# A change to a kernel

A Trainium2 kernel in raw Bass. Each change is traced through the code before it is run; then its result is given, and at the end why.

## The inputs

From the reference program:

~~~python
D_MODEL = 1024
BATCH = 1
SEQ = 512
DEPTH = 1
NSA_HEADS = 8
NSA_KV_GROUPS = 2
NSA_HEAD_DIM = 64
CMP_LEN = 32
CMP_STRIDE = 16
CMP_HIDDEN = 256
SEL_BLOCK = 64
SEL_TOPK = 16
WINDOW = 512
MLA_HEADS = 8
MLA_NOPE = 64
MLA_ROPE = 32
MLA_V = 64
MLA_Q_RANK = 384
MLA_KV_RANK = 256
ROPE_THETA = 10000.0
D_FF = 4 * D_MODEL
Q_BLOCK = 128
EPS = 1e-6
FORCE_BONUS = 1000.0
NSA_HG = NSA_HEADS // NSA_KV_GROUPS
NSA_Q_DIM = NSA_HEADS * NSA_HEAD_DIM
NSA_KV_DIM = NSA_KV_GROUPS * NSA_HEAD_DIM
IN_SPLITS = (NSA_Q_DIM, NSA_KV_DIM, NSA_KV_DIM, NSA_KV_DIM, NSA_KV_DIM, NSA_KV_DIM, NSA_KV_DIM,
             3 * NSA_HEADS, MLA_Q_RANK, MLA_KV_RANK, MLA_ROPE, D_MODEL, D_MODEL)
IN_DIM = sum(IN_SPLITS)
CHUNK = 64
HEAD_SIZE = 64
D_RWKV = D_MODEL
N_RWKV_HEADS = D_RWKV // HEAD_SIZE
D_CONV = D_MODEL
CONV_WIDTH = 31
D_DECAY_LORA = 64
D_AAA_LORA = 64
D_GATE_LORA = 128
D_FF_2 = 4 * D_MODEL
N_BRANCHES = 2
RMS_EPS = 1e-6
LN_EPS = 1e-5
GN_EPS = 64e-5
DECAY_OFFSET = 0.5
def setup_inputs(seed=0):
    out = dict(first_inputs(seed))
    for name, value in second_inputs(seed + 1).items():
        if name != "x":
            out[name + "_2"] = value
    return out
def setup_inputs(seed=0):
    import zlib
    import numpy as np
    out = dict(_drawn_inputs(seed))
    spreads = {}
    factors = {'b_ada': 2.791,
     'g_mix': 4.188,
     'pe_ck': 8.0,
     'pe_cv': 5.324,
     'g_cq': 8.0,
     'g_ckv': 7.805,
     'b_gate_2': 3.369,
     'aaa_a0_2': 3.689,
     'k_k_2': 28.258,
     'ln_x_g_2': 3.965,
     'ln_x_b_2': 8.0,
     'conv_b_2': 4.483,
     'conv_ln_g_2': 3.225,
     'conv_ln_b_2': 8.0,
     'norm_ff_g_2': 3.212}
    for name, (base, spread) in spreads.items():
        noise = np.random.default_rng([zlib.crc32(name.encode()), seed]).standard_normal(out[name].shape)
        drawn = base * np.exp(spread * noise) if base else spread * noise
        out[name] = __import__('jax').numpy.asarray(drawn.astype(out[name].dtype))
    for name, factor in factors.items():
        out[name] = (out[name] * factor).astype(out[name].dtype)
    return out
~~~

## The kernel

This version passes the check below. Parts that the changes do not touch are left out, as marked.

~~~python
from contextlib import ExitStack
import numpy as np
import concourse.bass as bass
from concourse import mybir
F32 = mybir.dt.float32
F32R = mybir.dt.float32r
ACT = mybir.ActivationFunctionType
ALU = mybir.AluOpType
AXIS = mybir.AxisListType.X
P = 128
S = 512
D = 1024
KT = D // P
TT = S // P
DFF = 4 * D
NCH = DFF // D
H, G, DH = 8, 2, 64
HG = H // G
CL, CS, CHID = 32, 16, 256
NC = S // CS - CL // CS + 1
LP = CL * DH // P
MH, NOPE, ROPE, MV = 8, 64, 32, 64
DQK = NOPE + ROPE
QR, KVR = 384, 256
EPS = 1e-6
BIG = 1e30
SLOPES = [2.0 ** (-8.0 * h / H) for h in range(1, H + 1)]
RH, RN = 16, 64
CH = 64
NCK = S // CH
LEVELS = 5
CONV = 31
LORA = 64
LN_EPS, GN_EPS = 1e-5, 64e-5
DECAY = float(np.exp(np.float32(-0.5)))
NBANK = 7
OBANK = 7
NRAW, NHL = 4, 2
RAW_FIRST, RAW_CK = 7, 6
EARLY = 3
def vec_columns():
    names = [("c", 8), ("b_ada", 48), ("g_mix", 8), ("g_cq", 3), ("g_ckv", 2), ("g_mlp", 8), ("g_final", 8),
             ("pe_ck", LP), ("pe_cv", LP), ("w_ck2", 256), ("w_cv2", 128), ("norm_mix_g_2", 8), ("b_gate_2", 16), ("mu_rkv_2", 24),
             ("mu_lora_2", 24), ("decay_w0_2", 8), ("aaa_a0_2", 8), ("k_k_2", 8), ("k_a_2", 8), ("r_k_2", 8), ("ln_x_g_2", 8),
             ("ln_x_b_2", 8), ("conv_w_2", CONV * 8), ("conv_b_2", 8), ("conv_ln_g_2", 8), ("conv_ln_b_2", 8),
             ("norm_ff_g_2", 8), ("norm_final_g_2", 8)]
    at, n = {}, 0
    for name, w in names:
        at[name] = n
        n += w
    return at, n
VEC, NVEC = vec_columns()
AHEAD = [("z", 11), ("z", 4), ("z", 12), ("z", 5), ("z", 13), ("z", 14), ("z", 15)]
FRONT = [("z", 10), ("bkv", 0), ("z", 7), ("bkv", 1), ("ck", 0, 0), ("ss", "cq"), ("ck", 0, 1), ("z", 9), ("root", "cq"), ("ck", 0, 2), ("ck", 0, 3),
         ("z", 6), ("norm", "cq"), ("ck", 1, 0), ("ck", 1, 1), ("ck", 1, 2), ("z", 8), ("kc",), ("ck", 1, 3), ("gt",), ("vt", 0), ("vt", 1),
         ("ss", "ckv"), ("z", 0), ("root", "ckv"), ("vc",), ("norm", "ckv")]
INSIDE = [("z", 1), ("z", 2), ("z", 3)]
Q_PARTS = {2 * TT * i + q: (f, 2 * q, 2 * q + 2) for i, f in enumerate(INSIDE) for q in range(4)}
CK_PARTS = LP // 4
Z_LATE = [f for f in FRONT if f[0] == "z"] + INSIDE
def ada_beside(f):
    n = Z_LATE.index(f)
    return [("ada", 2, n)] if n < KT else []
def begun(m):
    return min(m + 2, len(AHEAD))
# ... lines 66 to 85 left out
def mlp_order():
    order = [(1, 0)]
    for c in range(1, NCH):
        order += [(1, c), (2, c - 1)]
    return order + [(2, NCH - 1)]
def mlp_blocks(n):
    out = []
    for half, c in mlp_order():
        for m in range(KT):
            out += [("split", (f"fc{half}", n, c, m))] + ([("raw", ("ada", 5, m))] if (n, half, c) == (1, 1, 0) else [])
    return out
def parts(what, n):
    return [("part", what, KT * i // n, KT * (i + 1) // n) for i in range(n)]
def tile_ahead(j):
    k, r, v, g = (parts(what, 4) for what in (("rkv", j, 1), ("rkv", j, 0), ("rkv", j, 2), ("glu", j, 1)))
    return (k + [("lw2", j)] + r[:2] + [("mix", j, 1), ("scan", j)] + r[2:] + [("la2", j)] + v[:2] + [("mix", j, 0), ("kk", j)]
            + v[2:3] + [("lg2", j)] + v[3:] + [("kkss", j)] + g[:1] + [("mix", j, 2)] + g[1:2] + [("kkb", j)] + g[2:3] + [("bonus", j)]
            + g[3:] + [("at", j)])
def first_tile():
    v, g1, g0 = (parts(what, 1) for what in (("rkv", 0, 2), ("glu", 0, 1), ("glu", 0, 0)))
    k, r = parts(("rkv", 0, 1), KT), parts(("rkv", 0, 0), KT)
    normed = [("norm2", i) for i in range(KT)]
    last0, own0, last1, own1 = (parts(("lora", i, half), 1) for i in range(2) for half in (1, 0))
    return ([("scale", 0, 1)] + k[:-1] + r[:1] + k[-1:] + r[1:4] + [("factor", 1)] + normed[:2] + [("mix", 0, 1)] + normed[2:5] + r[4:]
            + normed[5:] + [("factor", 0), ("mix", 0, 0), ("scale", 0, 0)] + last0 + [("scale", 1, 1)] + own0
            + [("xn", 0), ("scale", 1, 0), ("hidden", 0)] + last1 + [("xput", 0)] + [("lw2", 0), ("la2", 0)] + own1 + [("scan", 0), ("hidden", 1), ("kk", 0)]
            + v + [("lg2", 0), ("kkss", 0), ("mix", 0, 2)] + g1 + [("kkb", 0)] + g0 + [("bonus", 0), ("at", 0), ("re", 0)])
# ... lines 113 to 117 left out
        def slot(taps):
            got = [ahead.pop(0)] if ahead else []
            while ahead and ahead[0][0] != "part":
                got.append(ahead.pop(0))
            return got + [("conv", j, taps)]
# ... lines 123 to 151 left out
GATES_IN = 5
POOL_F = 6
KK_EPS = 1e-12
RKV_SLOT = {1: 0, 0: 1, 2: 0}
IN_BANKS = ("lw2", "la2", "lg2", "kkss", "bonus", "tok", "mb", "mk", "inv", "akv", "ip", "iy", "tav", "rr", "pt", "qq", "st", "gnm", "gnv", "kkb", "gnb")
BLOCKS = weight_blocks()
BLOCK_AT = {what: b for b, (_, what) in enumerate(BLOCKS)}
def raw_slots():
    slot, turn, before = [], [], []
# ... lines 161 to 173 left out
RAW_SLOT, RAW_TURN, RAW_BEFORE = raw_slots()
SPLIT_AT = {}
# ... lines 176 to 178 left out
SPLITS = list(SPLIT_AT)
def place(s):
    return s if s < len(AHEAD) else (s - len(AHEAD)) % NHL
def place_before(s):
    return s - NHL if s >= len(AHEAD) + NHL else s - len(AHEAD)
NSA_UNITS = [(2 * m + i, qt, br) for m in range(H // 2) for qt in range(TT) for br in (1, 2) for i in range(2)]
PAIR_STEPS = 2 * TT
MLA_UNITS = [(2 * m + i, qt, None) for m in range(MH // 2) for qt in range(TT) for i in range(2)]
UNITS = {"nsa": NSA_UNITS, "mla": MLA_UNITS}
TOGETHER = {"nsa": 2, "mla": 2}
LAGS = {"nsa": (3, 4), "mla": (3, 4)}
PROBS = {tag: TOGETHER[tag] * (lag_t + 1) for tag, (lag_t, _) in LAGS.items()}
TURNED = {tag: TOGETHER[tag] * (lag_o - lag_t + 1) for tag, (lag_t, lag_o) in LAGS.items()}
# ... lines 192 to 194 left out
    both = lambda i: list(range(n * i, n * i + n))
# ... lines 196 to 208 left out
def attention_order(tag):
    for kind, us in attention_steps(tag):
        if kind == "Q" or kind[0] == "C":
            yield kind, us
            continue
        for u in us:
            yield kind, u
def attention_banks(tag):
    for kind, u in attention_order(tag):
        if kind == "Q" and u[2] == KT:
            yield u[0]
        elif kind in ("S", "PT"):
            yield kind, tag, u
        elif kind in ("CS", "CT"):
            yield from ((kind, tag, u, i) for i in range(2))
def bank_order():
    out = [("ss", "mix"), ("rb", "mix")] + AHEAD
    for f in FRONT:
        if f[0] == "ck":
            if f[2] == CK_PARTS - 1:
                out += [("ckh", f[1], ht) for ht in range(2)]
        elif f[0] not in ("bkv", "root"):
            out.append(("rb", f[1]) if f[0] == "norm" else f)
    out += list(attention_banks("nsa")) + [("ada", 2)]
    out += [("uq", h) for h in range(MH)] + [("uk", i) for i in range(MH // 2)] + [("uv", t) for t in range(TT)]
    out += list(attention_banks("mla"))
    out += [("gate", m) for m in range(9)] + [("ada", 3)] + [("gate", m) for m in range(9, 16)]
    for m in range(KT):
        out += [("on", m), ("om", m)] + ([("ada", 4)] if m == 0 else [])
    out += [("wo", m) for m in range(KT)]
    out += [("ss", "mlp"), ("rb", "mlp")]
    for half, c in mlp_order():
        for m in range(KT):
            out += [(f"fc{half}", 1, c, m)] + ([("ada", 5)] if (half, c, m) == (1, 1, 0) else [])
    out += [("ss", "final"), ("ss", "mix2")]
    for f in rwkv_order():
        if f[0] == "part" and f[3] == KT:
            if f[1] == ("rkv", 0, 0):
                out += [("rb", "mix2"), ("rb", "final")]
            out.append(f[1])
        elif f[0] in IN_BANKS:
            out.append(f)
    pr = [("pr", m) for m in range(KT)]
    out += [("convmean",)] + pr[:2] + [("ss", "conv"), pr[2], ("rb", "conv")] + pr[3:] + [("pc", m) for m in range(KT)]
    out += [("wo2", m) for m in range(KT)]
    second = [(f"fc{half}", 2, c, m) for half, c in mlp_order() for m in range(KT)]
    out += [("ss", "ff2"), second[0], ("rb", "ff2")] + second[1:]
    return out + [("ss", "final2"), ("rb", "final2")]
BANK_ORDER = bank_order()
FILL = {name: n for n, name in enumerate(BANK_ORDER)}
def bank_places():
    bank, turn, used, at = {}, {}, [0] * NBANK, [0] * 6
# ... lines 261 to 277 left out
        bank[name], turn[name] = b, used[b]
        used[b] += 1
    return bank, turn
BANK, TURN = bank_places()
LAST_BESIDE = [name for name in BANK_ORDER[:FILL["CS", "nsa", 0, 0]] if BANK[name] == NBANK - 1][-1]
def obank(pair):
    return OBANK - pair % 2
BLOCK_LAST = {}
# ... lines 286 to 288 left out
NORMS = [("mix", KT), ("cq", 3), ("ckv", 2), ("mlp", KT), ("final", KT), ("mix2", KT), ("conv", KT), ("ff2", KT),
         ("final2", KT)]
SQ_AT = {}
# ... lines 292 to 296 left out
SUM_OF = {"mix": 0, "mlp": 0, "final": 0, "mix2": 1, "conv": 0, "ff2": 1, "final2": 0}
ADD_AT = {e: n for n, e in enumerate(e for e in SQ_AT if e[0] in SUM_OF and e[1])}
SQ_SLOTS = [e for e in SQ_AT if e[0] not in SUM_OF or e[1]]
SQ_SLOT = {e: n for n, e in enumerate(SQ_SLOTS)}
def split_order():
    out = [("mix", k) for k in range(KT)] + [("cq", k) for k in range(3)] + [("ckv", k) for k in range(2)]
    out += [("y", m) for m in range(KT)] + [("mlp", k) for k in range(KT)]
    out += [("hid", 1, c, m) for c in range(NCH) for m in range(KT)]
    out += [("early2", k) for k in range(KT)] + [("mix2", k) for k in range(KT)] + [("conv", k) for k in range(KT)]
    out += [("y2", m) for m in range(KT)] + [("early", k) for k in range(KT)] + [("ff2", k) for k in range(KT)]
    return out + [("hid", 2, c, m) for c in range(NCH) for m in range(KT)]
SPLIT_EVENTS = split_order()
EVENT = {name: n for n, name in enumerate(SPLIT_EVENTS)}
NTMP = 3
ADA_AT = {what: n for n, what in enumerate(what for _, what in BLOCKS if what[0] == "ada")}
# ... lines 312 to 332 left out
def rwkv_constants():
    i, t = np.arange(P)[:, None], np.arange(P)[None, :]
    same = i // CH == t // CH
    own = lambda m: np.where(i < CH, m[:, :CH], m[:, CH:])
    out = [own(i < t), same & (i <= t), np.broadcast_to(np.arange(S) % CH > 0, (P, S))]
    for lv in range(LEVELS + 1):
        b = 1 << lv
        joins = (i // (2 * b) == t // (2 * b)) & (i // b % 2 == 0) & (t // b % 2 == 1)
        out.append(own(joins if lv == 0 else joins.T))
    out.append(own(i == t))
    out.append(i // RN == t // RN)
    return np.concatenate(out, 1).astype(np.float32)
CONSTS = {"rw": (1 + LEVELS + 1 + 1) * CH + 2 * P + S, "eye_ones": 2 * P + H // 2, "alibi": S, "cmpb": TT * NC, "causal": S, "rope": S}
def build_program(nc, io):
    x_in, vec_in, w_in, out = io["x"], io["vec"], io["w"], io["out"]
    ctx = ExitStack()
    with ctx:
        def sb(name, shape, dt=F32, at=ctx):
            return at.enter_context(nc.sbuf_tensor(name, shape, dt))
        def sem(name):
            return ctx.enter_context(nc.semaphore(name))
# ... lines 354 to 356 left out
        eye, ones = eye_ones[:, 0:P], eye_ones[:, P:2 * P]
# ... lines 358 to 361 left out
        ah = sb("ah", [P, 2, KT, S], F32R)
        tmp = sb("tmp", [P, NTMP, S])
        sq = sb("sq", [P, 2, S])
        sq_sum = sb("sq_sum", [P, 2, S])
        rs = sb("rs", [P, 2 * TT + len(NORMS) + KT])
        mod = sb("mod", [P, 48])
        modg = sb("modg", [P, 2 * KT])
        sb("to_line", [P, 32])
        psum = ctx.enter_context(nc.psum_tensor("psum", [P, 8, S], F32))
# ... lines 371 to 410 left out
        spread_x = [qT[:, i, :] for i in range(4)] + [ksd[:, i, :] for i in range(G)] + [kwd[:, i, :] for i in range(G)]
        mod_sum = [mod_sums[:, i, :] for i in range(2)]
# ... lines 413 to 423 left out
            bkv = sb("bkv", [P, 2, LP, G * NC], F32, at)
# ... lines 425 to 427 left out
        with ExitStack() as at:
            taken = [0]
            def work(name, cols):
                taken[0] += cols
                return sb(name, [P, cols], F32, at)
            def both(name, cols):
                return [work(f"{name}{hh}", cols)[:, :].rearrange("p (t n) -> p t n", t=TT) for hh in range(2)]
            rw = work("rw", CONSTS["rw"])
# ... lines 436 to 476 left out
            coh = sb("coh", [P, 2, KT, S], F32R, at)
            aoh = sb("aoh", [P, 2, KT, S], F32R, at)
            sg2 = sb("sg2", [P, 16, S], F32, at)
        ao_kept = nc.dram_tensor("ao_kept", (KT, P, S), F32, kind="Internal").ap()
        x_kept = nc.dram_tensor("x_kept", (P, KT * S), F32, kind="Internal").ap()
        with ExitStack() as at:
            hidden = [sb(f"hidden{i}", [P, 2, KT, S], F32R, at) for i in range(2)]
        x_loaded = [sem(f"x_loaded{i}") for i in range(KT // 2)]
        vec_loaded, vec_rest_loaded = sem("vec_loaded"), sem("vec_rest_loaded")
        mod_taken, mod_summed, mod_ready, x_scaled = sem("mod_taken"), sem("mod_summed"), sem("mod_ready"), sem("x_scaled")
        const_loaded = {n: sem(f"{n}_loaded") for n in CONSTS}
        w_loaded = [sem(f"w_loaded{i}") for i in range(NRAW + RAW_FIRST + RAW_CK)]
        raw_used = sem("raw_used")
        hi_done, lo_done = sem("hi_done"), sem("lo_done")
        filled = sem("filled")
        emptied = [sem(f"emptied{i}") for i in range(NBANK)]
        dve_step, act_step = sem("dve_step"), sem("act_step")
        sq_ready, sq_used, sq_added = sem("sq_ready"), sem("sq_used"), sem("sq_added")
        root_done, rs_ready = sem("root_done"), sem("rs_ready")
        pre_split, hi_ready, hl_ready = sem("pre_split"), sem("hi_ready"), sem("hl_ready")
# ... lines 497 to 522 left out
        def bank(name):
            return psum[:, BANK[name], :]
        def wait_filled(eng, name):
            eng.wait_ge(filled, FILL[name] + 1)
        def wait_emptied(eng, name):
            eng.wait_ge(emptied[BANK[name]], TURN[name] + 1)
        def emptied_by(ins, name):
            ins.then_inc(emptied[BANK[name]], 1)
        def roots(name):
            return rs[:, TT:2 * TT] if name == "mix2" else rs[:, 0:TT]
        def vcol(name, k=0, n=1):
            return vec[:, VEC[name] + k:VEC[name] + k + n]
        def wait_loaded(eng, what):
            b = BLOCK_AT[what]
            eng.wait_ge(w_loaded[RAW_SLOT[b]], 16 * (RAW_TURN[b] + 1))
        def raw_of(what):
            n = RAW_SLOT[BLOCK_AT[what]]
            if n < NRAW:
                return raw[:, n, :]
            return raw_first[:, n - NRAW, :] if n < NRAW + RAW_FIRST else raw_ck[:, n - NRAW - RAW_FIRST, :]
        def hi_weight(n):
            return whi[:, n, :] if n < NHL else (w_ahead if n < NHL + 3 else w_ahead2)[:, 2 * ((n - NHL) % 3), :]
        def lo_weight(n):
            return wlo[:, n, :] if n < NHL else (w_ahead if n < NHL + 3 else w_ahead2)[:, 2 * ((n - NHL) % 3) + 1, :]
        def spare(i):
            return ftok.rearrange("p t h a n -> p (t h a n)") if i == 0 else tav.rearrange("p t a h n -> p (t a h n)")
        def ada_sum(s):
            return {2: sq_sum, 3: sq, 4: sq, 5: sq_sum}[s][:, 0:2, :].rearrange("p a n -> p (a n)")
        def merge_gate(m):
            return (sg_in if m < GATES_IN else sg2)[:, m, :]
        def state(c):
            return qs[:, 0, :] if c == 1 else st[:, c, :]
        block = ctx.enter_context(nc.Block())
        @block.sync
        def _(sp):
# ... lines 558 to 563 left out
            for b, (kind, what) in enumerate(BLOCKS):
                if what[0] == "ck" and RAW_TURN[b] == 0:
                    wait_filled(sp, AHEAD[-1])
                if RAW_BEFORE[b] is not None:
                    old_kind, old = BLOCKS[RAW_BEFORE[b]]
# ... lines 569 to 572 left out
                    elif old[0] == "mod":
                        sp.wait_ge(mod_taken, KT * old[1] + 4 * old[2] + 4)
                    elif old[0] == "ck" and old[2] < CK_PARTS - 1:
                        sp.wait_ge(raw_used, old[1] * (CK_PARTS - 1) + old[2] + 1)
                    else:
                        wait_filled(sp, ("ckh", old[1], 1))
                sp.dma_start(raw_of(what), w_in[b]).then_inc(w_loaded[RAW_SLOT[b]], 16)
                if what == ("mod", KT - 1, 1):
                    sp.dma_start(vec[:, first:], vec_in[:, first:]).then_inc(vec_rest_loaded, 16)
# ... lines 582 to 588 left out
        @block.gpsimd
        def _(pool):
            low = [0]
            def weights_ahead(n):
                while low[0] <= min(n, len(SPLITS) - 1):
                    s = low[0]
                    pool.wait_ge(hi_done, s + 1)
                    pool.tensor_tensor(lo_weight(place(s)), raw_of(SPLITS[s]), hi_weight(place(s)).bitcast(F32), ALU.subtract).then_inc(lo_done, 1)
                    low[0] += 1
            wait_emptied(pool, ("rb", "mix"))
            for m in range(KT):
                pool.tensor_tensor(spread_x[m], x[:, m, :], sq_sum[:, 1, :], ALU.mult).then_inc(x_scaled, 1)
                weights_ahead(min(m, len(AHEAD) - 1))
            weights_ahead(SPLIT_AT["rkv", 0, 1] - 1)
            weights_ahead(SPLIT_AT["rkv", 0, 1] + 1)
            wait_filled(pool, ("fc2", 1, NCH - 1, KT - 1))
            pool.memset(rkvp[:, :, 0:1], 0.0).then_inc(zeros_done, 1)
            pool.memset(upad[:, 0:CONV - 1], 0.0).then_inc(zeros_done, 1)
            pool.memset(ewall[:, :, 0:1], 1.0).then_inc(zeros_done, 1)
            weights_ahead(SPLIT_AT["rkv", 0, 1])
            for i in range(2):
                pool.memset(spare(i)[:, 0:1], 0.0).then_inc(zeros_done, 1)
            psteps = 0
            for f in rwkv_order():
# ... lines 613 to 616 left out
                elif kind == "norm2":
                    e = EVENT["mix2", j]
                    pool.wait_ge(hi_ready, e + 1)
                    pool.tensor_tensor(ah[:, 1, j, :], tmp[:, e % NTMP, :], ah[:, 0, j, :].bitcast(F32), ALU.subtract).then_inc(hl_ready, 1)
                elif kind == "kk":
                    pool.wait_ge(kmod_ready, j + 1)
# ... lines 623 to 660 left out
        def _(pe):
            fills = [0]
            def begin(name):
                assert FILL[name] == fills[0], (name, BANK_ORDER[fills[0]])
                fills[0] += 1
                free(name)
            def free(name):
                if TURN[name]:
                    pe.wait_ge(emptied[BANK[name]], TURN[name])
            def three(dst, w, wcols, a, k, first, last, a_moving=True):
                wh, wl = hi_weight(w)[:, wcols], lo_weight(w)[:, wcols]
                h_, l_ = a[:, 0, k], a[:, 1, k]
                if a_moving:
                    pe.matmul(dst, wh, h_, start=first, stop=False)
                    pe.matmul(dst, wh, l_, start=False, stop=False)
                    return pe.matmul(dst, wl, h_, start=False, stop=last)
                pe.matmul(dst, h_, wh, start=first, stop=False)
                pe.matmul(dst, l_, wh, start=False, stop=False)
                return pe.matmul(dst, h_, wl, start=False, stop=last)
            def product(name, what, a, kts, col0=0, event=None):
                s = SPLIT_AT[what]
                pe.wait_ge(lo_done, s + 1)
                begin(name)
                for i, k in enumerate(kts):
                    if event is not None:
                        pe.wait_ge(hl_ready, EVENT[event + (i,)] + 1)
                    mm = three(bank(name), place(s), slice(col0 + i * P, col0 + i * P + P), a, k, i == 0, i == len(kts) - 1)
                mm.then_inc(filled, 1)
            def ada(s):
                begin(("ada", s))
                pe.wait_ge(ada_used, KT * (s - 1))
                for n in range(KT):
                    mm = pe.matmul(bank(("ada", s))[:, n:n + 1], ada_sum(s)[:, n * P:n * P + P], ones[:, 0:1], start=True, stop=True)
                mm.then_inc(filled, 1)
            def product_pair(names, a, event, lag=2):
                for name in names:
                    pe.wait_ge(lo_done, SPLIT_AT[name] + 1)
                    begin(name)
                for i in range(KT + lag):
                    if i < KT:
                        pe.wait_ge(hl_ready, EVENT[event + (i,)] + 1)
                    for name, k in zip(names, (i, i - lag)):
                        if 0 <= k < KT:
                            mm = three(bank(name), place(SPLIT_AT[name]), slice(k * P, k * P + P), a, k, k == 0, k == KT - 1)
                            if k == KT - 1:
                                mm.then_inc(filled, 1)
            def sum_squares(name):
                for k in range(dict(NORMS)[name]):
                    sum_step(name, k)
# ... lines 710 to 724 left out
            def sum_total(name):
                begin(("ss", name))
                pe.wait_ge(sq_added, ADD_AT[name, KT - 1] + 1)
                for t in range(TT):
                    mm = pe.matmul(bank(("ss", name))[:, t:t + 1], sq_sum[:, SUM_OF[name], t * P:t * P + P], ones[:, 0:1],
                                   start=True, stop=True)
                mm.then_inc(filled, 1)
            def spread(name):
                begin(("rb", name))
                pe.wait_ge(rs_ready, [n for n, _ in NORMS].index(name) + 1)
                for t in range(TT):
                    mm = pe.matmul(bank(("rb", name))[:, t * P:t * P + P], roots(name)[:, t:t + 1].to_broadcast([P, P]), eye, start=True, stop=True)
                mm.then_inc(filled, 1)
            def attention(tag, units, at):
                base = {"nsa": 0, "mla": len(NSA_UNITS)}[tag]
                probs, turned, scores, values = at
                for kind, us in attention_steps(tag):
# ... lines 742 to 756 left out
                    if kind == "CT":
                        pe.wait_ge(c_ready, us + 1)
                        for i in range(2):
                            begin(("CT", tag, us, i))
                            for qt in range(TT):
                                mm = pe.transpose(bank(("CT", tag, us, i))[0:NC, qt * P:qt * P + P], cp[:, i, qt, :], eye)
                            mm.then_inc(filled, 1)
                        continue
                    if kind == "CO":
# ... lines 766 to 777 left out
                    if kind == "Q":
# ... lines 779 to 785 left out
                        if k1 == KT:
                            assert FILL[what] == fills[0], what
                            fills[0] += 1
                            mm.then_inc(filled, 1)
                        continue
                    h0, qt, br = units[us[0]]
                    if kind == "S":
                        for u in us:
                            begin(("S", tag, u))
                        for u in us:
                            q, k, w = scores(*units[u])
                            pe.matmul(bank(("S", tag, u))[:, 0:w], q, k, start=True, stop=True).then_inc(filled, 1)
                    elif kind == "PT":
                        for u in us:
                            begin(("PT", tag, u))
                            pe.wait_ge(p_ready, base + u + 1)
                            for kt, (_, n) in enumerate(values(*units[u])):
                                mm = pe.transpose(bank(("PT", tag, u))[0:n, kt * P:kt * P + P],
                                                  probs[:, u % PROBS[tag], kt * P:kt * P + n], eye)
                            mm.then_inc(filled, 1)
                    else:
                        for u in us:
# ... lines 808 to 823 left out
            def compressed_hidden(kv, q):
                if q == 0:
                    for ht in range(2):
                        free(("ckh", kv, ht))
                    pe.wait_ge(bkv_ready, kv + 1)
                wait_loaded(pe, ("ck", kv, q))
                w = raw_of(("ck", kv, q))
                for ht in range(2):
# ... lines 832 to 834 left out
                                       bkv[:, kv, lp, :], start=lp == 0, stop=lp == LP - 1)
                    if q == CK_PARTS - 1:
                        assert FILL["ckh", kv, ht] == fills[0]
                        fills[0] += 1
                        mm.then_inc(filled, 1)
                    elif ht == 1:
                        mm.then_inc(raw_used, 1)
            def sum_mod(m):
                pe.wait_ge(mod_taken, KT * m + KT)
                for i in range(2):
                    mm = pe.matmul(psum[:, OBANK, 2 * m + i:2 * m + i + 1], mod_sum[m % 2][:, i * P:i * P + P], ones[:, 0:1], start=True, stop=True)
                mm.then_inc(mod_summed, 1)
            def ahead(e, k):
                name = AHEAD[e]
                if k == 0:
                    pe.wait_ge(lo_done, SPLIT_AT[name] + 1)
                    free(name)
                pe.wait_ge(hl_ready, EVENT["mix", k] + 1)
                mm = three(bank(name), place(SPLIT_AT[name]), slice(k * P, k * P + P), ah, k, k == 0, k == KT - 1)
                if k == KT - 1:
                    assert FILL[name] == fills[0], name
                    fills[0] += 1
                    mm.then_inc(filled, 1)
            pe.wait_ge(const_loaded["eye_ones"], 16)
            sum_total("mix")
# ... lines 860 to 871 left out
            for f in FRONT:
# ... lines 873 to 881 left out
                elif kind == "vt":
                    begin(f)
                    wait_emptied(pe, ("z", (7, 9)[f[1]]))
                    for t in range(TT):
                        mm = pe.transpose(bank(f)[:, t * P:t * P + P], vT[:, f[1], t * P:t * P + P], eye)
                    mm.then_inc(filled, 1)
                elif kind == "gt":
                    begin(f)
                    wait_emptied(pe, ("z", 10))
                    for t in range(TT):
                        mm = pe.transpose(bank(f)[:, t * 32:t * 32 + 32], gT[:, t * P:t * P + P], eye[0:32, 0:32])
                    mm.then_inc(filled, 1)
                elif kind == "kc":
                    begin(f)
                    for ht in range(2):
                        wait_emptied(pe, ("ckh", 0, ht))
                        mm = pe.matmul(bank(f)[:, 0:G * NC], vcol("w_ck2", ht * P, P), hid[:, 0, ht, :], start=ht == 0, stop=ht == 1)
                    mm.then_inc(filled, 1)
                elif kind == "vc":
                    begin(f)
                    for g in range(G):
                        for ht in range(2):
                            wait_emptied(pe, ("ckh", 1, ht))
                            mm = pe.matmul(bank(f)[0:NC, g * DH:g * DH + DH], hid[:, 1, ht, g * NC:g * NC + NC],
                                           vcol("w_cv2", ht * DH, DH), start=ht == 0, stop=ht == 1)
                    mm.then_inc(filled, 1)
            def nsa_scores(h, qt, br):
                rows = slice(64 * (h % 2), 64 * (h % 2) + 64)
                q = qT[rows, h // 2, qt * P:qt * P + P]
                return q, (ksd, kwd)[br - 1][rows, h // HG, 0:qt * P + P], qt * P + P
            def nsa_values(h, qt, br):
                g = h // HG
                return [(vtok[:, br - 1, kt, g * DH:g * DH + DH], P) for kt in range(qt + 1)]
# ... lines 915 to 932 left out
            def mla_scores(h, qt, br):
                return qcat[0:DQK, h, qt * P:qt * P + P], kcat[0:DQK, h, 0:qt * P + P], qt * P + P
            def mla_values(h, qt, br):
                return [(vm[:, kt, h * MV:h * MV + MV], P) for kt in range(qt + 1)]
# ... lines 937 to 1148 left out
            for k in range(KT):
                pe.wait_ge(conv_done, k + 1)
                mm = pe.matmul(bank(("convmean",)), ones, x[:, k, :], start=k == 0, stop=k == KT - 1)
            mm.then_inc(filled, 1)
            pe.wait_ge(ao_ready, KT)
            for m in range(KT):
# ... lines 1155 to 1163 left out
            for m in range(EARLY):
# ... lines 1165 to 1167 left out
                for k in range(KT):
# ... lines 1169 to 1172 left out
                    if m == 0:
                        pe.wait_ge(hl_ready, EVENT["early", k] + 1)
                    mm = three(bank(what), place(SPLIT_AT[what]), slice(k * P, k * P + P), hidden[1], k, k == 0, k == KT - 1)
                assert FILL[what] == fills[0], what
                fills[0] += 1
                mm.then_inc(filled, 1)
            mlp(2, ("ff2",), ("final2",))
            spread("final2")
        @block.scalar
        def _(act):
            split = [0]
            def weights_ahead(n):
                while split[0] <= min(n, len(SPLITS) - 1):
                    s = split[0]
                    if SPLITS[s][0] == "lora":
                        act.wait_ge(lora_scaled, 1 + 2 * SPLITS[s][1] + (1 - SPLITS[s][2]))
                    else:
                        wait_loaded(act, SPLITS[s])
                    if s >= len(AHEAD):
                        act.wait_ge(filled, BLOCK_LAST[SPLITS[place_before(s)]] + 1)
                    act.activation(hi_weight(place(s)), raw_of(SPLITS[s]), ACT.Copy).then_inc(hi_done, 1)
                    split[0] += 1
            def squares(name, src, wait):
                for k in range(dict(NORMS)[name]):
                    wait(k)
                    square(name, k, src[:, k, :])
            def square(name, k, src, scale=1.0):
                if name in SUM_OF and k == 0:
                    dst = sq_sum[:, SUM_OF[name], :]
                    for nm, _ in NORMS[:[nm for nm, _ in NORMS].index(name)]:
                        if SUM_OF.get(nm) == SUM_OF[name]:
                            wait_filled(act, ("ss", nm))
                else:
                    n = SQ_SLOT[name, k]
                    dst = sq[:, n % 2, :]
                    if n >= 2:
# ... lines 1209 to 1211 left out
                        elif old[1] == dict(NORMS)[old[0]] - 1:
                            wait_filled(act, ("ss", old[0]))
                        else:
                            used = sum(1 for q, kk in SQ_SLOTS[:n - 1] if q not in SUM_OF and kk < dict(NORMS)[q] - 1)
                            act.wait_ge(sq_used, used)
                act.activation(dst, src, ACT.Square, scale=scale).then_inc(sq_ready, 1)
            def root(name):
                wait_emptied(act, ("ss", name))
                act.activation(roots(name), roots(name), ACT.Sqrt).then_inc(root_done, 1)
            def high(event, dst, bias=0.0):
                n = EVENT[event]
                act.wait_ge(pre_split, n + 1)
                act.activation(dst, tmp[:, n % NTMP, :], ACT.Identity, bias=bias).then_inc(hi_ready, 1)
            def empty(name, dst, src=None, **kw):
                wait_filled(act, name)
                emptied_by(act.activation(dst, bank(name) if src is None else src, kw.pop("func", ACT.Copy), **kw), name)
            act.wait_ge(const_loaded["eye_ones"], 16)
            act.activation(rs[:, 2 * TT:2 * TT + 1], ones[:, 0:1], ACT.Sqrt)
            squares("mix", x, lambda k: act.wait_ge(x_loaded[k // 2], 16))
            root("mix")
            weights_ahead(0)
            empty(("rb", "mix"), sq_sum[:, 1, :])
            weights_ahead(1)
            for m in range(KT):
                n = EVENT["mix", m]
                act.wait_ge(x_scaled, m + 1)
                act.wait_ge(mod_ready, 2 * m + 2)
                if n >= NTMP:
                    act.wait_ge(hl_ready, n - NTMP + 1)
                act.activation(tmp[:, n % NTMP, :], spread_x[m], ACT.Identity, bias=mod[:, m:m + 1], scale=modg[:, m:m + 1]).then_inc(pre_split, 1)
                high(("mix", m), ah[:, 0, m, :])
                weights_ahead(begun(m + 1) - 1)
            latent = {"cq": (0, 3), "ckv": (3, 2)}
            for f in AHEAD + FRONT:
                kind = f[0]
                if kind == "ss":
# ... lines 1248 to 1393 left out
            def final_squares(k):
                wait_emptied(act, ("fc2", 1, NCH - 1, k))
                square("final", k, x[:, k, :])
                square("mix2", k, x[:, k, :], scale=vcol("g_final", k))
                high(("early2", k), ah[:, 0, k, :])
            def final2_squares(k):
                wait_emptied(act, ("fc2", 2, NCH - 1, k))
                square("final2", k, x[:, k, :])
# ... lines 1402 to 1571 left out
        def _(dve):
            steps = [0]
            def step(ins):
                steps[0] += 1
                ins.then_inc(dve_step, 1)
                dve.wait_ge(dve_step, steps[0])
            def mean_square(name, n, eps=EPS):
                wait_filled(dve, ("ss", name))
                emptied_by(dve.tensor_scalar(rs[:, 0:TT], bank(("ss", name))[:, 0:TT], 1.0 / n, eps, ALU.mult, ALU.add), ("ss", name))
            def add_square(name, k):
                dve.wait_ge(sq_ready, SQ_AT[name, k] + 1)
                if k > 1:
                    dve.wait_ge(sq_added, ADD_AT[name, k - 1] + 1)
                total = sq_sum[:, SUM_OF[name], :]
                dve.tensor_tensor(total, total, sq[:, SQ_SLOT[name, k] % 2, :], ALU.add).then_inc(sq_added, 1)
            def inverse_root(name):
                dve.wait_ge(root_done, [n for n, _ in NORMS].index(name) + 1)
                dve.reciprocal(roots(name), roots(name)).then_inc(rs_ready, 1)
            def spread_used(name):
                c = 2 * TT + [n for n, _ in NORMS].index(name)
                emptied_by(dve.tensor_copy(rs[:, c:c + 1], bank(("rb", name))[:, 0:1]), ("rb", name))
            def low(event, dst_hi, dst_lo, bias=0.0):
                n = EVENT[event]
                dve.wait_ge(hi_ready, n + 1)
                dve.scalar_tensor_tensor(dst_lo, tmp[:, n % NTMP, :], bias, dst_hi.bitcast(F32), ALU.add,
                                         ALU.subtract).then_inc(hl_ready, 1)
            def slot(event):
                n = EVENT[event]
                if n >= NTMP:
                    dve.wait_ge(hl_ready, n - NTMP + 1)
                return tmp[:, n % NTMP, :]
            def normed(name, n, src, gain, dst, k0, tiles, bias=None, used=True):
                mean_square(name, n)
                inverse_root(name)
                normalize_tiles(name, src, gain, dst, k0, tiles, bias, used)
            def normalize_tiles(name, src, gain, dst, k0, tiles, bias=None, used=True):
                wait_filled(dve, ("rb", name))
                for k in range(tiles + 1):
                    if k < tiles:
                        dve.scalar_tensor_tensor(slot((name, k)), src[:, k, :], gain(k), bank(("rb", name)), ALU.mult,
                                                 ALU.mult).then_inc(pre_split, 1)
                    if k:
                        low((name, k - 1), dst[:, 0, k0 + k - 1, :], dst[:, 1, k0 + k - 1, :], bias(k - 1) if bias else 0.0)
                if used:
                    spread_used(name)
            def ada_take(s, k):
                what = ("ada", s, k)
                n = ADA_AT[what]
                wait_loaded(dve, what)
                if k == 0:
                    if s == 4:
                        wait_filled(dve, ("ada", 3))
                    ins = dve.tensor_scalar(ada_sum(s), raw_of(what), vcol("c", k), None, ALU.mult)
                else:
                    dve.wait_ge(ada_used, n)
                    ins = dve.scalar_tensor_tensor(ada_sum(s), raw_of(what), vcol("c", k), ada_sum(s), ALU.mult, ALU.add)
                ins.then_inc(ada_used, 1)
            def ada_done(s):
                wait_filled(dve, ("ada", s))
                emptied_by(dve.tensor_tensor(mod[:, KT * s:KT * s + KT], bank(("ada", s))[:, 0:KT], vcol("b_ada", KT * s, KT), ALU.add),
                           ("ada", s))
            def take_mod(m, k):
                if k % 4 == 0:
                    wait_loaded(dve, ("mod", m, k // 4))
                w, total = raw_of(("mod", m, k // 4))[:, k % 4 * 2 * P:k % 4 * 2 * P + 2 * P], mod_sum[m % 2]
                if k == 0:
                    if m >= 2:
                        dve.wait_ge(mod_summed, m - 1)
                    ins = dve.tensor_scalar(total, w, vcol("c", k), None, ALU.mult)
                else:
                    dve.wait_ge(mod_taken, KT * m + k)
                    ins = dve.scalar_tensor_tensor(total, w, vcol("c", k), total, ALU.mult, ALU.add)
                ins.then_inc(mod_taken, 1)
            def mod_tile(m):
                dve.wait_ge(mod_summed, m + 1)
                both = psum[:, OBANK, 2 * m:2 * m + 2]
                dve.tensor_tensor(mod[:, m:m + 1], both[:, 0:1], vcol("b_ada", m), ALU.add).then_inc(mod_ready, 1)
                dve.scalar_tensor_tensor(modg[:, m:m + 1], both[:, 1:2], mod[:, KT + m:KT + m + 1], vcol("g_mix", m), ALU.add,
                                         ALU.mult).then_inc(mod_ready, 1)
            for k in range(1, KT):
                add_square("mix", k)
            dve.wait_ge(vec_loaded, 16)
            step(dve.tensor_scalar(mod[:, KT:2 * KT], vcol("b_ada", KT, KT), 1.0, None, ALU.add))
            for k in range(KT):
                if k == 2:
                    mean_square("mix", D)
                if k == 4:
                    inverse_root("mix")
                take_mod(0, k)
            for m in range(KT):
                if m == 0:
                    mod_tile(m)
                for k in range(KT if m + 1 < KT else 0):
                    take_mod(m + 1, k)
                    if m and k == 1:
                        mod_tile(m)
                    if k == 4:
                        low(("mix", m), ah[:, 0, m, :], ah[:, 1, m, :])
                if m == KT - 1:
                    mod_tile(m)
                    low(("mix", m), ah[:, 0, m, :], ah[:, 1, m, :])
            dve.wait_ge(vec_rest_loaded, 16)
            for f in FRONT:
                kind = f[0]
                if kind == "z":
                    for what in ada_beside(f):
                        ada_take(*what[1:])
                elif kind == "bkv":
                    kv = f[1]
                    wait_emptied(dve, ("z", 4 + kv))
# ... lines 1682 to 1694 left out
                    normalize_tiles("cq", zd, lambda k: vcol("g_cq", k), cqh, 0, 3)
                elif f == ("norm", "ckv"):
                    normalize_tiles("ckv", zd[:, 3:5, :], lambda k: vcol("g_ckv", k), cqh, 3, 2)
            def attention(tag, units, probs, st, bias, slope, gate):
# ... lines 1699 to 1701 left out
                def normalize(u):
                    h, qt, br = units[u]
                    w = qt * P + P
                    dve.wait_ge(exp_done, base + u + 1)
                    total, inv = st[:, u % PROBS[tag], 1:2], st[:, u % PROBS[tag], 2:3]
                    step(dve.reciprocal(inv, total))
                    pr = probs[:, u % PROBS[tag], 0:w]
                    if gate is None:
                        ins = dve.tensor_scalar(pr, pr, inv, None, ALU.mult)
                    else:
                        ins = dve.tensor_scalar(pr, pr, inv, gate(h, qt, br), ALU.mult, ALU.mult)
                    ins.then_inc(p_ready, 1)
                for kind, u in attention_order(tag):
                    if kind == "CS":
# ... lines 1716 to 1724 left out
                        dve.scalar_tensor_tensor(cparts, cm[:, :].unsqueeze(2).to_broadcast([P, 2 * TT, NC]), 1e25, cparts, ALU.min,
                                                 ALU.subtract).then_inc(cneg_ready, 1)
                        continue
                    if kind == "CN":
# ... lines 1729 to 1748 left out
                        emptied_by(dve.tensor_tensor_reduce(probs[:, u % PROBS[tag], 0:w], bank(("S", tag, u))[:, 0:w], bias(qt, br),
                                                            slope(h), 1e25, ALU.add, ALU.min, st[:, u % PROBS[tag], 0:1]), ("S", tag, u))
# ... lines 1751 to 1763 left out
            def nsa_bias(qt, br):
                return alibi[:, S - P - qt * P:S]
# ... lines 1766 to 1827 left out
                                step(dve.tensor_tensor(sq[:, e % 2, :], sq[:, e % 2, :], bank(("rb", "ff2")), ALU.mult))
# ... lines 1829 to 1860 left out
            def normed_in_place(name, gain):
                mean_square(name, D)
                inverse_root(name)
                wait_filled(dve, ("rb", name))
                for k in range(KT):
                    dve.scalar_tensor_tensor(x[:, k, :], x[:, k, :], vcol(gain, k), bank(("rb", name)), ALU.mult, ALU.mult).then_inc(xn_ready, 1)
                spread_used(name)
# ... lines 1868 to 1913 left out
                        step(dve.tensor_copy(sq[:, 0, :], bank(("rb", "mix2"))))
# ... lines 1915 to 2090 left out
            def gated(name, m):
                i = m if name == "pr" else 8 + m
                wait_emptied(dve, ("gate2", i))
                wait_filled(dve, (name, m))
                emptied_by(dve.tensor_tensor(merge_gate(i), bank((name, m)), merge_gate(i), ALU.mult), (name, m))
# ... lines 2096 to 2135 left out
def tiles_of(w):
    k, n = w.shape
    return w.reshape(k // P, P, n).transpose(1, 0, 2).reshape(P, -1)
def columns_of(v):
    return v.reshape(-1, P).T
def padded(a, n=D):
    return a if a.shape[1] == n else np.concatenate([a, np.zeros((P, n - a.shape[1]), a.dtype)], 1)
# ... lines 2143 to 2196 left out
def kernel(**inputs):
# ... lines 2198 to 2218 left out
    both = np.concatenate([w["decay_w2_2"], w["aaa_a2_2"]], 0)
# ... lines 2220 to 2223 left out
    io = {n: nc.dram_tensor(f"in_{n}", a.shape, F32, kind="ExternalInput").ap() for n, a in arrays.items()}
    io["out"] = nc.dram_tensor("out", (P, KT * S), F32, kind="ExternalOutput").ap()
# ... lines 2226 to 2230 left out
~~~

## The check

Each version is built for the chip and then run in the instruction-level simulator with its race detector on. The run must end, and the outputs must be finite and agree with the reference within bounds. A version can fail by a data race, a semaphore race, a deadlock, NaN or inf, wrong values, a read of memory that it has not written, or a refusal by the build. The simulator fills memory that was never written with NaN and refuses most reads of bytes that still belong to an earlier tile.

## Change 1, to the kernel above

~~~diff
--- before.py
+++ after.py
@@ -50,8 +50,8 @@
         n += w
     return at, n
 VEC, NVEC = vec_columns()
-AHEAD = [("z", 11), ("z", 4), ("z", 12), ("z", 5), ("z", 13), ("z", 14), ("z", 15)]
-FRONT = [("z", 10), ("bkv", 0), ("z", 7), ("bkv", 1), ("ck", 0, 0), ("ss", "cq"), ("ck", 0, 1), ("z", 9), ("root", "cq"), ("ck", 0, 2), ("ck", 0, 3),
+AHEAD = [("z", 11), ("z", 4), ("z", 12), ("z", 5), ("z", 13), ("z", 14)]
+FRONT = [("z", 15), ("z", 10), ("bkv", 0), ("z", 7), ("bkv", 1), ("ck", 0, 0), ("ss", "cq"), ("ck", 0, 1), ("z", 9), ("root", "cq"), ("ck", 0, 2), ("ck", 0, 3),
          ("z", 6), ("norm", "cq"), ("ck", 1, 0), ("ck", 1, 1), ("ck", 1, 2), ("z", 8), ("kc",), ("ck", 1, 3), ("gt",), ("vt", 0), ("vt", 1),
          ("ss", "ckv"), ("z", 0), ("root", "ckv"), ("vc",), ("norm", "ckv")]
 INSIDE = [("z", 1), ("z", 2), ("z", 3)]
@@ -222,7 +222,7 @@
         elif kind in ("CS", "CT"):
             yield from ((kind, tag, u, i) for i in range(2))
 def bank_order():
-    out = [("ss", "mix"), ("rb", "mix")] + AHEAD
+    out = [("ss", "mix"), ("rb", "mix"), ("mods",)] + AHEAD
     for f in FRONT:
         if f[0] == "ck":
             if f[2] == CK_PARTS - 1:
@@ -483,7 +483,8 @@
             hidden = [sb(f"hidden{i}", [P, 2, KT, S], F32R, at) for i in range(2)]
         x_loaded = [sem(f"x_loaded{i}") for i in range(KT // 2)]
         vec_loaded, vec_rest_loaded = sem("vec_loaded"), sem("vec_rest_loaded")
-        mod_taken, mod_summed, mod_ready, x_scaled = sem("mod_taken"), sem("mod_summed"), sem("mod_ready"), sem("x_scaled")
+        mod_taken, mod_summed, mod_ready = sem("mod_taken"), sem("mod_summed"), sem("mod_ready")
+        x_first, x_scaled = sem("x_first"), sem("x_scaled")
         const_loaded = {n: sem(f"{n}_loaded") for n in CONSTS}
         w_loaded = [sem(f"w_loaded{i}") for i in range(NRAW + RAW_FIRST + RAW_CK)]
         raw_used = sem("raw_used")
@@ -595,10 +596,15 @@
                     pool.wait_ge(hi_done, s + 1)
                     pool.tensor_tensor(lo_weight(place(s)), raw_of(SPLITS[s]), hi_weight(place(s)).bitcast(F32), ALU.subtract).then_inc(lo_done, 1)
                     low[0] += 1
+            weights_ahead(1)
             wait_emptied(pool, ("rb", "mix"))
             for m in range(KT):
-                pool.tensor_tensor(spread_x[m], x[:, m, :], sq_sum[:, 1, :], ALU.mult).then_inc(x_scaled, 1)
-                weights_ahead(min(m, len(AHEAD) - 1))
+                e = EVENT["mix", m]
+                pool.wait_ge(hi_ready, e + 1)
+                pool.tensor_tensor(ah[:, 1, m, :], tmp[:, e % NTMP, :], ah[:, 0, m, :].bitcast(F32), ALU.subtract).then_inc(hl_ready, 1)
+                if m + 2 < KT:
+                    pool.tensor_tensor(spread_x[m + 2], x[:, m + 2, :], sq_sum[:, 1, :], ALU.mult).then_inc(x_scaled, 1)
+                weights_ahead(min(m + 2, len(AHEAD) - 1))
             weights_ahead(SPLIT_AT["rkv", 0, 1] - 1)
             weights_ahead(SPLIT_AT["rkv", 0, 1] + 1)
             wait_filled(pool, ("fc2", 1, NCH - 1, KT - 1))
@@ -841,9 +847,16 @@
                         mm.then_inc(raw_used, 1)
             def sum_mod(m):
                 pe.wait_ge(mod_taken, KT * m + KT)
+                if m == 0:
+                    free(("mods",))
                 for i in range(2):
-                    mm = pe.matmul(psum[:, OBANK, 2 * m + i:2 * m + i + 1], mod_sum[m % 2][:, i * P:i * P + P], ones[:, 0:1], start=True, stop=True)
-                mm.then_inc(mod_summed, 1)
+                    mm = pe.matmul(bank(("mods",))[:, 2 * m + i:2 * m + i + 1], mod_sum[m % 2][:, i * P:i * P + P], ones[:, 0:1], start=True, stop=True)
+                if m < KT - 1:
+                    mm.then_inc(mod_summed, 1)
+                else:
+                    assert FILL["mods",] == fills[0]
+                    fills[0] += 1
+                    mm.then_inc(filled, 1)
             def ahead(e, k):
                 name = AHEAD[e]
                 if k == 0:
@@ -1229,13 +1242,19 @@
             act.activation(rs[:, 2 * TT:2 * TT + 1], ones[:, 0:1], ACT.Sqrt)
             squares("mix", x, lambda k: act.wait_ge(x_loaded[k // 2], 16))
             root("mix")
-            weights_ahead(0)
+            weights_ahead(1)
             empty(("rb", "mix"), sq_sum[:, 1, :])
-            weights_ahead(1)
             for m in range(KT):
                 n = EVENT["mix", m]
-                act.wait_ge(x_scaled, m + 1)
-                act.wait_ge(mod_ready, 2 * m + 2)
+                if m < 2:
+                    act.wait_ge(x_first, m + 1)
+                else:
+                    act.wait_ge(x_scaled, m - 1)
+                if m < KT - 1:
+                    act.wait_ge(mod_ready, 2 * m + 2)
+                else:
+                    act.wait_ge(mod_ready, 2 * m + 1)
+                    wait_emptied(act, ("mods",))
                 if n >= NTMP:
                     act.wait_ge(hl_ready, n - NTMP + 1)
                 act.activation(tmp[:, n % NTMP, :], spread_x[m], ACT.Identity, bias=mod[:, m:m + 1], scale=modg[:, m:m + 1]).then_inc(pre_split, 1)
@@ -1633,21 +1652,29 @@
             def take_mod(m, k):
                 if k % 4 == 0:
                     wait_loaded(dve, ("mod", m, k // 4))
-                w, total = raw_of(("mod", m, k // 4))[:, k % 4 * 2 * P:k % 4 * 2 * P + 2 * P], mod_sum[m % 2]
+                w, total = raw_of(("mod", m, k // 4))[:, k % 4 * 2 * P:k % 4 * 2 * P + 2 * P], psum[:, OBANK, S // 2:S // 2 + 2 * P]
+                if k == KT - 1 and m >= 2:
+                    dve.wait_ge(mod_summed, m - 1)
+                if m or k:
+                    dve.wait_ge(mod_taken, KT * m + k)
                 if k == 0:
-                    if m >= 2:
-                        dve.wait_ge(mod_summed, m - 1)
                     ins = dve.tensor_scalar(total, w, vcol("c", k), None, ALU.mult)
                 else:
-                    dve.wait_ge(mod_taken, KT * m + k)
-                    ins = dve.scalar_tensor_tensor(total, w, vcol("c", k), total, ALU.mult, ALU.add)
+                    into = mod_sum[m % 2] if k == KT - 1 else total
+                    ins = dve.scalar_tensor_tensor(into, w, vcol("c", k), total, ALU.mult, ALU.add)
                 ins.then_inc(mod_taken, 1)
             def mod_tile(m):
-                dve.wait_ge(mod_summed, m + 1)
-                both = psum[:, OBANK, 2 * m:2 * m + 2]
+                if m < KT - 1:
+                    dve.wait_ge(mod_summed, m + 1)
+                else:
+                    wait_filled(dve, ("mods",))
+                both = bank(("mods",))[:, 2 * m:2 * m + 2]
                 dve.tensor_tensor(mod[:, m:m + 1], both[:, 0:1], vcol("b_ada", m), ALU.add).then_inc(mod_ready, 1)
-                dve.scalar_tensor_tensor(modg[:, m:m + 1], both[:, 1:2], mod[:, KT + m:KT + m + 1], vcol("g_mix", m), ALU.add,
-                                         ALU.mult).then_inc(mod_ready, 1)
+                ins = dve.scalar_tensor_tensor(modg[:, m:m + 1], both[:, 1:2], mod[:, KT + m:KT + m + 1], vcol("g_mix", m), ALU.add, ALU.mult)
+                if m < KT - 1:
+                    ins.then_inc(mod_ready, 1)
+                else:
+                    emptied_by(ins, ("mods",))
             for k in range(1, KT):
                 add_square("mix", k)
             dve.wait_ge(vec_loaded, 16)
@@ -1659,17 +1686,14 @@
                     inverse_root("mix")
                 take_mod(0, k)
             for m in range(KT):
-                if m == 0:
-                    mod_tile(m)
-                for k in range(KT if m + 1 < KT else 0):
-                    take_mod(m + 1, k)
-                    if m and k == 1:
+                for k in range(KT if m + 1 < KT else 2):
+                    if m + 1 < KT:
+                        take_mod(m + 1, k)
+                    if m == 0 and k < 2:
+                        wait_filled(dve, ("rb", "mix"))
+                        dve.tensor_tensor(spread_x[k], x[:, k, :], bank(("rb", "mix")), ALU.mult).then_inc(x_first, 1)
+                    if k == 1:
                         mod_tile(m)
-                    if k == 4:
-                        low(("mix", m), ah[:, 0, m, :], ah[:, 1, m, :])
-                if m == KT - 1:
-                    mod_tile(m)
-                    low(("mix", m), ah[:, 0, m, :], ah[:, 1, m, :])
             dve.wait_ge(vec_rest_loaded, 16)
             for f in FRONT:
                 kind = f[0]
~~~

### Trace

1. The hunks, in order.
 - `AHEAD` loses `("z", 15)` (six entries left); `FRONT` gains it in first place.
 - `bank_order` gains `("mods",)` at fill index 2.
 - A new semaphore `x_first`.
 - Pool: `weights_ahead(1)` first, then the low halves of `ah[:, 1, m]` (`hl_ready`), and `spread_x[2..7]` (`x_scaled`).
 - PE `sum_mod`: writes `bank(("mods",))` rather than bank 7; the last trip increments `filled` rather than `mod_summed`.
 - ACT: `weights_ahead(1)` before the copy of `rb`; waits on `x_first`, `x_scaled`, `mod_ready`, `emptied`.
 - DVE `take_mod`: the running total goes into `psum[:, 7, 256:512]`, the last sum into `mod_sum[m % 2]`. `mod_tile` reads `mods`.
 - DVE main loop: two `spread_x` tiles read from the `rb` bank; `low("mix")` is gone.

2. Places and splits. `place(s)` gives 0..5 for AHEAD; s = 6 (z15, provided the blocks follow the lists) gives (6-6)%2 = 0, s = 7 gives 1. `place_before(6)`: 6 >= 8 is false, so 6-6 = 0, which is z11, the holder of place 0. ACT waits for `filled` of z11 before overwriting `whi[0]`. s = 8 gives 8-2 = 6, also place 0. The indices agree. `Z_LATE` grows from 9 to 10 entries; its first eight are z15, 10, 7, 9, 6, 8, 0, 1, so `("ada", 2, 0..7)` still has eight holders. `weight_blocks` and `raw_slots` are partly left out, so raw slots cannot be followed.

3. Banks. There are seven banks for ss, rb, mods and six open AHEAD tiles. Six AHEAD plus mods make seven, as the seven AHEAD did before. `bank_places` is left out; `free` guards every reuse by `emptied`. The fill order needs `sum_mod(7)` to come before any AHEAD tile finishes: `ahead(e, 7)` waits for `hl_ready` of mix 7, which needs mod tile 7, so the order holds if PE calls `sum_mod` first; lines 860 to 871, with those calls, are left out.

4. Does the PSUM total break an engine rule? `tensor_scalar` writes fp32 PSUM from SBUF `w`; `scalar_tensor_tensor` takes `w` from SBUF and `total` from PSUM, with the scalar from SBUF. The Trainium skill's PSUM page allows VectorE 4-byte writes and at most one PSUM tensor input; that is met. Columns 256 to 511 lie inside bank 7. The k = 0 write covers all 256 columns before the k = 1 read.

5. Is `total` ordered between trips? At m = 0, k = 0 there is no wait; at k = 1 `mod_taken` >= 1. At m = 1, k = 0 the wait is for 8, so the k = 7 read of the old total is complete. At m = 7, k = 7 the wait is for 63. `mod_sum[m % 2]` is overwritten only at k = 7: m = 2 waits for `mod_summed` >= 1, so `sum_mod(0)` has read; m = 7 waits for 6. PE increments it up to 7. Both counts are reachable.

6. Does PE collide with DVE in a bank? Bank 7 now has only DVE in this phase, and `sum_mod(7)` waits for `mod_taken` 64 before PE can reach attention. In mods, `mod_tile(m)` runs at k = 1 of `take_mod(m+1)`, and `sum_mod(m+1)` waits for 8m+16, an increment from a later DVE instruction. The last tile uses `filled`. Ordered.

7. `mod_ready` counts. Tiles 0 to 6 give 14, and tile 7 gives one more, 15. ACT waits 2, 4, ..., 14, then 15 plus `emptied` of mods, which the last `modg` write increments. All reachable.

8. Can the new Pool and ACT loop hang? ACT `weights_ahead(1)` gives `hi_done` 2, so Pool's first call ends. ACT m = 0 waits for `x_first` 1, which needs only the `rb` fill and DVE; `mod_ready` 2 needs `sum_mod(0)`. Then `high` raises `hi_ready` to 1 and ACT splits weight 2. Pool m = 0: `hl_ready` 1, `spread_x[2]`, low weight 2. ACT m = 2 waits for `x_scaled` 1; m = 3 for `x_scaled` 2 and `hl_ready` 1; m = 7 for `x_scaled` 6 (from Pool m = 5) and `hl_ready` 5. Pool m = 3 needs weight 5, and ACT splits it at m = 3. No cycle among the printed waits.

9. Who increments `hl_ready`? Pool gives 1 to 8, DVE gives 9 on for cq. DVE's cq `low` waits for `hi_ready` 9, and cq comes from z tiles that need every mix half, so Pool's eight precede. Tile `tmp[n % 3]` is rewritten by ACT only after `hl_ready` n-2, now raised by its reader Pool.

10. Can PE overwrite `rb` before DVE reads it? ACT alone raises `emptied` for it, while DVE reads it for tiles 0 and 1. An AHEAD tile in that bank waits for that `emptied`, and PE also waits for `hl_ready` of mix k. Mix 0 and 1 descend from `x_first` 1 and 2. Under round-robin the sixth AHEAD tile holds the bank, begun at m = 4, well after mix 1.

11. Do ACT and DVE read the `rb` bank at once? ACT's `empty(("rb", "mix"), ...)` and DVE's `tensor_tensor` each wait only for `filled`; nothing orders the two reads. The Trainium skill's PSUM page counts ScalarE-read against VectorE-read in one bank as a collision on the chip. As bytes, two reads do not conflict; whether the simulator's detector raises read against read is not shown. This remains a real risk.

12. What went with the removed `low("mix", m)`? It made DVE wait for `hi_ready` 8, hence for Pool's last read of `sq_sum[:, 1, :]`. DVE's next write there is `ada_take(2, 0)`, at the first FRONT entry, since `ada_sum(2)` is `sq_sum`. Its remaining order comes through `mod_tile(7)`, that is PE's `sum_mod(7)`. If PE calls `ahead(e, 6)` before it, `hl_ready` of mix 6 follows Pool's `spread_x[7]` on the same cores, and the write is ordered. If only mix 5 has been waited for, `spread_x[7]` could still be reading unless the raw-slot waits help. The deciding lines, 860 to 871 and `raw_slots`, are left out; the passing order of data (tile m's halves due before `sum_mod(m+1)`) favours the ordered case.

13. First reads of new names: `spread_x[0]` and `spread_x[1]` are written by DVE, with x tiles 0 and 1 loaded before ACT's squares, on which DVE waited through `sq_ready`. ACT reads them after `x_first`. Closed.

14. Weighing. No certain fault follows from printed lines. The riskiest accesses are the shared read of `rb` in step 11, two reads with no byte conflict, and the `sq_sum` reuse in step 12, closed if PE waits for mix 6 before the last `mods` sum. Counts, banks and waits otherwise agree. The forecast is a pass, with a data race or bank conflict as the main alternative.

Verdict before the run: it passes the check (chance of passing: 60 in 100).

### Result

The version failed with a data race.

~~~text
PsumBankConflict: PSUM bank conflict (core 0): Activation READ(psum) and the earlier DVE READ(psum) both use PSUM bank 1, partitions 0-31, and nothing orders them: the earlier instruction is DVE instruction #20 and engine Activation is only synchronized with DVE instructions through #14.
Prior Instruction I-17660 : DVE TensorTensor wait:S[filled]>=2 out=[dt.float32@qT_set:[[2048, 128], [1, 512]]] in=[dt.float32@x_set:[[4096, 128], [1, 512]], dt.float32@psum_set+512:[[4096, 128], [1, 512]]] op=AluOpType.mult  update:S[x_first]++1
Current Instruction I-14730 : ACT Activation wait:S[filled]>=2 out=[dt.float32@sq_sum_set+512:[[1024, 128], [1, 512]]] in=[dt.float32@psum_set+512:[[4096, 128], [1, 512]], 0, 1, 0] func=ActivationFunctionType.Copy  update:S[emptied1]++1
~~~

## Trying a fix

Step 11 found this: DVE #20 (I-17660, `x_first`) and ACT's copy I-14730 (`emptied1`) both read bank 1 on `filled` >= 2; ACT had seen DVE only through #14. The copy must follow `x_first` 2, so `emptied` also covers DVE. Step 12's `sq_sum` reuse likewise waits for `x_scaled`.

~~~diff
--- before.py
+++ after.py
@@ -1244,4 +1244,5 @@
             root("mix")
             weights_ahead(1)
+            act.wait_ge(x_first, 2)
             empty(("rb", "mix"), sq_sum[:, 1, :])
             for m in range(KT):
@@ -1696,4 +1697,5 @@
                         mod_tile(m)
             dve.wait_ge(vec_rest_loaded, 16)
+            dve.wait_ge(x_scaled, KT - 2)
             for f in FRONT:
                 kind = f[0]
~~~

ACT now reads the bank only after both DVE reads, and its `emptied` orders the next PE fill after all three. DVE reaches `x_first` 2 without needing the copy, so no cycle arises. `x_scaled` ends at 6, which equals KT - 2, and Pool gets there before mod tile 7 is needed. The main remaining risk is a fault in the left-out PE order or raw slots, hidden so far by the early stop. A pass is more likely than not. Chance of passing: 73 in 100.

The patched version passed the check.

The run confirms that with `act.wait_ge(x_first, 2)` the check raises no bank conflict; the patched version was not run on a chip. That hunk cures the fault: ACT's copy can no longer overlap DVE's two multiplies. The `x_scaled` hunk rests on left-out lines and was not tested alone, so it may be more order than needed. DVE could instead wait for `emptied`, leaving PE's refill to the mix chain; that form was not run, and it rests on the left-out PE lines and bank places.

## Why change 1 failed

The rule comes from the message: two engines may not use one PSUM bank in the same quadrant of 32 partitions with nothing ordering them, even for reads. A shared wait for the fill puts both reads after PE's write and neither after the other.

Before the change ACT alone read this bank after its fill, and its `emptied` covered all use of it.

The chip is exposed too: the Trainium skill's PSUM page reports that this pairing raises `PSUM_COLLISION`, mostly with wrong data for colliding readers. Whether the two overlap in time on a given run is not shown.

The trace in hindsight. Step 11 had the exact pair and the PSUM page's rule for it, and rightly left it as "a real risk", but set a doubt beside it: "As bytes, two reads do not conflict; whether the simulator's detector raises read against read is not shown". The false step is the weighing: step 14 counted the pair as "two reads with no byte conflict", although bytes do not decide a bank conflict. It also wrote "No certain fault follows from printed lines", though the printed waits leave the two reads unordered on every schedule.

Step 10 looked at the same bank only for PE's overwrite and took its bank from an assumed round-robin. In the patched version `emptied` follows both DVE reads directly, so that assumption is no longer needed.

Step 12's `sq_sum` suspicion remains open for the change alone. The patched version waits for `x_scaled` there, which orders Pool's last read whatever the left-out lines do, and its pass does not show that the wait was needed.

To carry over. When a change gives a filled PSUM bank a second reader on another engine, look for a chain of waits that orders one reader after the other; a shared wait for the fill does not order them, and read against read in the same quadrant of one bank counts as a conflict.
